# A change to a kernel

A Trainium2 kernel in raw Bass. Each change is traced through the code before it is run; then its result is given, and at the end why.

## The inputs

From the reference program:

~~~python
D_MODEL = 1024
BATCH = 1
SEQ = 128
DEPTH = 2
DEC_BATCH = 1
DEC_SEQ = 256
PAST_LEN = 128
GRID_W = 64
HEAD_DIM = 64
NA_HEADS = 4
NA_WIN_H = 8
NA_WIN_W = 16
MLA_HEADS = 6
MLA_Q_RANK = 256
MLA_KV_RANK = 128
MLA_NOPE_DIM = 64
MLA_ROPE_DIM = 32
MLA_V_DIM = 64
MLA_QK_DIM = MLA_NOPE_DIM + MLA_ROPE_DIM
SWA_HEADS = 6
SWA_KV_HEADS = 2
SWA_WINDOW = 128
ROPE_BASE = 10000.0
Q_BLOCK = 128
N_EXPERTS = 16
N_EXPERT_GROUPS = 4
EXPERTS_PER_GROUP = N_EXPERTS // N_EXPERT_GROUPS
TOP_K = 2
D_EXPERT = 512
RMS_EPS = 1e-6
N_MOD = 6
NA_IN = 3 * NA_HEADS * HEAD_DIM
MLA_IN = MLA_Q_RANK + MLA_KV_RANK + MLA_ROPE_DIM
SWA_IN = (SWA_HEADS + 2 * SWA_KV_HEADS) * HEAD_DIM
IN_WIDTH = NA_IN + MLA_IN + SWA_IN
MIX_WIDTH = NA_HEADS * HEAD_DIM + MLA_HEADS * MLA_V_DIM + SWA_HEADS * HEAD_DIM
kernel_name = "hybrid_prefix_flow_trunk_step"
~~~

The reference program's inputs, by name, type and shape:

~~~text
x_prompt: float32 [1, 128, 1024]
x_sample: float32 [1, 256, 1024]
c: float32 [1, 1024]
cache_na_k: float32 [1, 2, 128, 4, 64]
cache_na_v: float32 [1, 2, 128, 4, 64]
cache_mla_ckv: float32 [1, 2, 128, 128]
cache_mla_kpe: float32 [1, 2, 128, 32]
cache_swa_k: float32 [1, 2, 128, 2, 64]
cache_swa_v: float32 [1, 2, 128, 2, 64]
c_ctx: float32 [1024]
w_ada: float32 [2, 1024, 6144]
b_ada: float32 [2, 6144]
g_attn: float32 [2, 1024]
w_in: float32 [2, 1024, 1824]
g_mla_q: float32 [2, 256]
w_mla_qb: float32 [2, 256, 576]
g_mla_kv: float32 [2, 128]
w_mla_kvb: float32 [2, 128, 768]
na_rpb: float32 [2, 4, 15, 31]
swa_sink: float32 [2, 6]
w_out: float32 [2, 1024, 1024]
g_ffn: float32 [2, 1024]
w_router: float32 [1024, 16]
b_router: float32 [16]
w_gate: float32 [2, 16, 1024, 512]
w_up: float32 [2, 16, 1024, 512]
w_down: float32 [2, 16, 512, 1024]
g_final: float32 [1024]
~~~

## The kernel

This version passes the check below. Parts that the changes do not touch are left out, as marked.

~~~python
from contextlib import ExitStack
import numpy as np
import concourse.bass as bass
from concourse import mybir
F32 = mybir.dt.float32
F32R = mybir.dt.float32r
BF16 = mybir.dt.bfloat16
I32 = mybir.dt.int32
ALU = mybir.AluOpType
ACT = mybir.ActivationFunctionType
AX = mybir.AxisListType
P = 128
D = 1024
KT = D // P
DEPTH = 2
TP = 128
TS = 256
T = TP + TS
NT = T // P
TK = T + 128
GW = 64
GR = TS // GW
HD = 64
NAH, NWH, NWW = 4, 8, 16
MH, QR, KR, ND, RD, VD = 6, 256, 128, 64, 32, 64
QKD = ND + RD
SH, SKV = 6, 2
SWIN = 128
NE, NG, EPG, TOPK = 16, 4, 4, 2
DE = 512
EPS = 1e-6
# ... lines 32 to 37 left out
BIG = 2048.0
TW = 2 * GW
DRS = 2 * GR - 1
# ... lines 41 to 43 left out
PASSES = NT
MOE_CH = 3 * NE
# ... lines 46 to 49 left out
ADA_ALL = ADA_FIRST + ADA_ATT + ADA_ROUTE[0] + ADA_BETWEEN + ADA_ROUTE[1]
# ... lines 51 to 53 left out
STREAM = [[("in", i) for i in IN_ORDER] + [("out", i) for i in range(N_OUT)] for _ in range(DEPTH)]
# ... lines 55 to 57 left out
MOE_AT = [len(x) for x in STREAM]
LAYER_AT = [0, MOE_AT[0] + MOE_CH]
assert all((a + b) % SLOTS == 0 for a, b in zip(MOE_AT, LAYER_AT)) and LAYER_AT[1] % SLOTS == 0
PARTS = {("in", 2): 2, ("in", 3): 6, ("out", 0): 3, ("out", 1): 3}
# ... lines 62 to 69 stand in the diff
KEPT_W = CONST_W - 2 * TS
def constants():
    c = np.zeros((P, CONST_W), np.float32)
    def put(name, v, rows=slice(0, P)):
        a, w = CONST[name]
        c[rows, a:a + w] = v
    i = np.arange(P)
# ... lines 77 to 86 stand in the diff
    put("rotm", r, slice(0, QKD))
    put("iota", i[None, :] + 1)
    t = np.arange(TS)
    row, col = (t // GW).astype(np.float32), (t % GW).astype(np.float32)
    def angles(rot):
        per = rot // 2
        inv = (np.float32(10000.0) ** (-np.arange(0, per, 2, dtype=np.float32) / np.float32(per))).astype(np.float32)
        return np.concatenate([row[:, None] * inv, col[:, None] * inv], axis=-1).astype(np.float32)
    a = angles(HD)
    cs, sn = np.cos(a).T, np.sin(a).T
    put("cos", np.concatenate([cs, cs, cs, cs]))
    put("sin", np.concatenate([-sn, sn, -sn, sn]))
    a = angles(RD)
    cs, sn = np.cos(a).T, np.sin(a).T
    put("cosm", np.concatenate([cs, cs]), slice(ND, QKD))
    put("sinm", np.concatenate([-sn, sn]), slice(ND, QKD))
    q = np.arange(GW)
    start = np.clip(q - NWW // 2, 0, GW - NWW)
    ok = (q[None, :] >= start[:, None]) & (q[None, :] < start[:, None] + NWW)
    put("colmask", np.where(np.concatenate([ok, ok]), 0.0, NEG))
    qp = np.arange(P)
    kp = np.arange(TS)
    put("swamask", np.concatenate([np.where(np.abs(kp[None, :] - (qt * P + qp[:, None])) <= SWIN, 0.0, NEG)
# ... lines 110 to 116 stand in the diff
    return [rows[0]] + [j for pair in zip(rows[1:] + [None], turned) for j in pair if j]
def ada_in_step(i):
    if i % 2 or i // 2 > len(ADA_ATT):
        return []
# ... lines 121 to 125 left out
def job_order():
# ... lines 127 to 149 left out
    at, signalled, busy, where = 0, [0] * NB, [None] * NB, {}
    for j in order:
# ... lines 152 to 156 left out
        before = {busy[k] for k in taken if busy[k] is not None}
# ... lines 158 to 179 left out
    return (PIECES + KT) * l + PIECES * which
def roots_before(l, which):
    return 4 * l + 3 * which
def build(nc, A, C_dram, O):
# ... lines 184 to 193 stand in the diff
        cst = sb("cst", [P, KEPT_W])
        zT = sb("zT", [P, KT, T])
        hT = sb("hT", [P, KT, T])
        vT = sb("vT", [P, 2, P])
        modT = sb("modT", [P, DEPTH, 48, 2])
        gain = sb("gain", [P, 2, KT, 2])
# ... lines 200 to 206 stand in the diff
        st = sb("st", [P, 4, 6, 2])
        nsink = sb("nsink", [P, DEPTH, 3, 2])
        wr = sb("wr", [P, KT, NE])
# ... lines 210 to 223 stand in the diff
                at[0] = base
# ... lines 225 to 231 stand in the diff
        vecs = c3(carve(2 * P), 2)
        swaf = carve(2 * TS)
        qna = c3(carve(2 * T, 0), 2)
        kna = c3(carve(2 * TK), 2)
        vna = c3(carve(4 * NAH * HD), 4)
        kpeT = carve(TK)
        mq = c3(carve(MH * T), MH)
        mk_at = at[0]
        mk = c3(carve(MH * TK), MH)
        mv = c3(carve(4 * MH * VD), 4)
        swq = c3(carve(3 * T), 3)
# ... lines 243 to 256 left out
        sqm = c3(carve(3 * T), 3)
        cq = c3(carve(2 * T, pr_at), 2)
        ropet = c3(carve(2 * TS), 2)
        ckvT = carve(TK)
        bpad = carve(TW)
        swq_sw, swk_sw = hT[:, 3:6, 0:TS], arow[:, 0:TS]
        rows_o = hT[:, 6:8, :].rearrange("p a b -> p (a b)")[:, 0:4 * P + RD]
        grow = c3(carve(2 * D, 0), 2)
        xs_hi, xs_lo = (c3(carve(D, src=work_r), KT) for _ in range(2))
        ysb = c3(carve(2 * D), 2)
        sa = carve(DE)
# ... lines 268 to 277 stand in the diff
        assert at[0] <= 6 * D
        hrow = [grow[:, 0, :], grow[:, 1, :], carve(D, 6 * D)]
        rlog = carve(T)
        yl = carve(2 * NT * D, yl_at).rearrange("p (t k d) -> p t k d", t=NT, k=2)
        def cv(name):
            a, w = CONST[name]
            return cst[:, a:a + w]
        ident, ones = cv("ident"), cv("ones")
        hscr = nc.dram_tensor("hscr", [T, D], F32, kind="Internal").ap()
        yscr = nc.dram_tensor("yscr", [TOPK * T, D], F32, kind="Internal").ap()
        bscr = nc.dram_tensor("bscr", [DEPTH * NAH * DRS, GW * TW], F32, kind="Internal").ap()
        bmscr = nc.dram_tensor("bmscr", [P, DEPTH, 2 * NAH * TS], F32, kind="Internal").ap()
        every_bank = ctx.enter_context(nc.psum_tensor("bank", [P, 8, 512], F32))
        banks = [every_bank[:, b, :] for b in range(8)]
# ... lines 292 to 294 left out
        bS = (bA, bG, bU, bY[0])
# ... lines 296 to 335 left out
        s_rexp = sem("s_rexp")
        s_mask = sem("s_mask")
        s_counted = sem("s_counted")
        s_cnt = sem("s_cnt")
# ... lines 340 to 345 stand in the diff
        s_xt = sem("s_xt")
        s_xh = sem("s_xh")
        s_xs = sem("s_xs")
        s_hi = sem("s_hi")
        s_lo = sem("s_lo")
        s_hu = sem("s_hu")
        s_gd = sem("s_gd")
        s_gu = sem("s_gu")
        s_sg = sem("s_sg")
        s_a = sem("s_a")
        s_at = sem("s_at")
# ... lines 357 to 364 left out
        s_gf = {(l, p): [sem(f"s_g_{l}{p}{i}") for i in range(2)] for l in range(DEPTH) for p in range(1, PASSES)}
        s_scf = {(l, p): [sem(f"s_sc_{l}{p}{i}") for i in range(2)] for l in range(DEPTH) for p in range(1, PASSES)}
# ... lines 367 to 371 left out
        def wait(eng, s, v):
            if isinstance(v, int) and v <= 0:
                return
            eng.wait_ge(s, v)
# ... lines 376 to 384 left out
        def filled(j, ins):
            ins.then_inc(s_fill[JOB[j][0]], 1)
# ... lines 387 to 391 left out
        def evac(j, ins):
            ins.then_inc(s_evac[JOB[j][0]], 1)
        def read_out(eng, j):
            eng.wait_ge(s_evac[JOB[j][0]], JOB[j][1] + 1)
        class Chain:
            def __init__(self, eng, s):
                self.eng, self.s, self.n = eng, s, 0
            def __call__(self, ins):
                self.n += 1
                ins.then_inc(self.s, 1)
# ... lines 402 to 430 left out
        def chunk_no(l, p, e, kind):
            first = MOE_CH * (PASSES * l + p)
# ... lines 433 to 451 left out
        def _(sp):
# ... lines 453 to 462 left out
            for t in range(NT):
                src = A["x_prompt"][0] if t == 0 else A["x_sample"][0, (t - 1) * P:t * P, :]
                sp.dma_start(xrows[:, t, :], src).then_inc(s_x[t], 16)
            def chunk(l, k, parts):
# ... lines 467 to 473 left out
                for dst, src in parts(ring[slot][:]):
                    sp.dma_start(dst, src).then_inc(s_land[slot], 16)
# ... lines 476 to 506 left out
            for l in range(DEPTH):
# ... lines 508 to 515 left out
                def load(l, p, slot, use, w, e):
                    src = w[l, e] if isinstance(e, int) else w[l, bass.ds(e, 1)].rearrange("a p n -> (a p) n")
                    sp.dma_start(ring[slot][:], src).then_inc(moe_land(l, p, slot, 0)[0], 16)
                def stream(p):
                    n = PASSES * l + p
                    def before(slot):
# ... lines 522 to 529 left out
                    def step(i, u):
                        e = 2 * i + 1 + u
                        for kind, (w, s, back) in enumerate(((wg_d, s_gd, 1), (wu_d, s_gu, 1), (wd_d, s_y, 2))):
# ... lines 533 to 535 left out
                            elif isinstance(i, int) and i == 0:
                                sp.wait_ge((s_gd, s_gu)[slot], n * NE + 1)
# ... lines 538 to 546 left out
                    sp.wait_ge(s_gd, n * NE + NE - 1)
# ... lines 548 to 553 left out
                def skip_streams(p, many):
                    for s in s_land2:
                        wait(sp, s, 16 * (MOE_CH // SLOTS) * ((PASSES - 1) * l + p - 1))
                        for _ in range(many):
                            sp.sem_inc(s, 16 * MOE_CH // SLOTS)
# ... lines 559 to 568 left out
        def _(pe):
            mm = nc.tensor.matmul
# ... lines 571 to 615 left out
            for l in range(DEPTH):
                def ada(j, l=l):
                    kind, x, c = j[0], int(j[1]), int(j[2:])
                    if kind == "A":
                        w = arrived(pe, l, ("ada", x, c)).rearrange("p (k n) -> p k n", k=KT)
                        b = fill_begin((l, j))
                        for k in range(KT):
                            last = mm(b[32 * (k % 4):32 * (k % 4) + 32, :], sil32[:, k, :], w[:, k, :], start=(k < 4), stop=(k >= 4),
                                      skip_group_check=True)
# ... lines 625 to 726 left out
                def scores(i):
# ... lines 728 to 745 left out
                    if t > 0 and g == "swa":
                        for s in range(2):
                            last = mm(b[:, s, 0:TS], identb[:], swab[:, (t - 1) * TS:t * TS], start=False, stop=True,
                                      skip_group_check=True)
# ... lines 750 to 758 left out
                def values(i):
# ... lines 760 to 764 left out
                    if t == 0:
                        wait(pe, s_o, l * 8 + i // 3 - 1)
# ... lines 767 to 799 left out
                for k in range(KT):
                    h_ready(l, 1, k)
                    last = mm(b[32 * (k % 4):32 * (k % 4) + 32, 0:T], wr32[:, k, :], hT[:, k, :], start=(k < 4), stop=(k >= 4),
                              skip_group_check=True)
# ... lines 804 to 807 left out
                for t in range(NT):
                    last = turn_(b[:, t * P:(t + 1) * P], rlog[:, t * P:(t + 1) * P], ident)
                filled((l, "routerT"), last)
                for i in range(1, 2 * NT):
                    t, h = divmod(i, 2)
                    turn4((l, f"hr{t}{h}"), lambda k: hT[:, 4 * h + k, t * P:(t + 1) * P])
# ... lines 814 to 828 stand in the diff
                for bk in range(NB):
# ... lines 830 to 843 stand in the diff
                        for k in range(KT):
                            last = turn_(bX[k // 4][:, (k % 4) * P:(k % 4 + 1) * P], grow[:, par, k::KT], ident)
                        last.then_inc(s_xt, 1)
                    def product(outs, x_hi, x_lo, slot, m, done):
# ... lines 848 to 850 left out
                        for half, b in enumerate(outs):
                            for k in range(nk):
                                mm(b[:], x_hi[:, k, :], hi[:, k, half, :], start=(k == 0), stop=False)
                                last = mm(b[:], x_lo[:, k, :], hi[:, k, half, :], start=False, stop=False)
                        last.then_inc(s_hu, 1)
                        pe.wait_ge(s_lo, m + 1)
# ... lines 857 to 860 left out
                    def gate_up(e, slots):
                        pe.wait_ge(s_xs, n * NE + e + 1)
                        wait(pe, s_a, n * NE + e)
                        product([bG], xs_hi, xs_lo, slots[0], chunk_no(l, p, e, 0), s_gd)
                        product([bU], xs_hi, xs_lo, slots[1], chunk_no(l, p, e, 1), s_gu)
                    def down(e, slot):
                        pe.wait_ge(s_as, n * NE + e + 1)
                        wait(pe, s_ys, n * NE + e)
                        product(bY, aT_hi, aT_lo, slot, chunk_no(l, p, e + 1, 2), s_y)
                    def turn_a(e):
                        pe.wait_ge(s_a, n * NE + e + 1)
                        for k in range(4):
                            last = turn_(bA[:, k * P:(k + 1) * P], sa[:, k::4], ident)
# ... lines 874 to 883 stand in the diff
                        gate_up(e, [place(u, kind)[0] for kind in range(2)])
                        if not last:
                            tokens(e + 1, u, (g0 if u == 0 else g1) + 16 * i + 32)
                        down(e - 1, place(u, 2)[0])
# ... lines 888 to 894 left out
                    down(NE - 1, SLOTS - 1)
                experts(0)
                pe.wait_ge(s_cnt, l + 1)
# ... lines 898 to 904 stand in the diff
                done = PASSES * (l + 1)
                pe.wait_ge(s_xs, done * NE)
                pe.wait_ge(s_as, done * NE)
# ... lines 908 to 934 left out
        def _(act):
            A_ = nc.scalar.activation
            act.wait_ge(s_silx, 1)
            A_(sil[:, 1, :], sil[:, 0, :], ACT.Exp, scale=-1.0).then_inc(s_silx, 1)
            def copy(j, dst, n, rows=slice(0, P), scale=1.0):
                b = take(act, j)
                src = b[rows, 0:n]
                if len(dst.shape) == 3:
                    src = src.rearrange("p (a b) -> p a b", a=dst.shape[1])
# ... lines 944 to 966 left out
            def ada_row(l, j):
                if j[0] == "A":
                    before = ADA_ALL.index((int(j[1]), int(j[2:]))) - 1
# ... lines 970 to 973 left out
            for l in range(DEPTH):
# ... lines 975 to 1024 left out
                def exps(i):
# ... lines 1026 to 1041 left out
                    for s in range(2):
                        ins = A_(pr[(2 * i + s) % 6][:, 0:n], b[:, s], ACT.Exp, bias=st[:, r, 0, s:s + 1],
# ... lines 1044 to 1072 left out
                A_(rw[:, 0, :], rw[:, 0, :], ACT.Exp, scale=-1.0).then_inc(s_rexp, 1)
# ... lines 1074 to 1080 left out
                def experts(p):
                    n = PASSES * l + p
                    def upper(e, kind, slot, i=0, use=0):
# ... lines 1084 to 1086 left out
                        if not (isinstance(e, int) and e == 0):
                            act.wait_ge(s_hu, m - 1)
                            act.wait_ge(s_lo, m - 1)
                        A_(w_hi[:, slot % 2, :], ring[slot][:], ACT.Copy).then_inc(s_hi, 1)
                    def tokens_upper(e):
                        act.wait_ge(s_xt, n * NE + e + 1)
                        wait(act, s_gu, n * NE + e)
                        A_(xs_hi[:, 0:4, :], bX[0][:].rearrange("p (k s) -> p k s", k=4), ACT.Copy)
                        A_(xs_hi[:, 4:8, :], bX[1][:].rearrange("p (k s) -> p k s", k=4), ACT.Copy).then_inc(s_xh, 1)
                    def silu(e):
                        act.wait_ge(s_gd, n * NE + e + 1)
                        wait(act, s_at, n * NE + e)
                        A_(sa, bG[:], ACT.Silu).then_inc(s_sg, 1)
                    def turned_upper(e):
                        act.wait_ge(s_at, n * NE + e + 1)
                        wait(act, s_y, n * NE + e)
                        A_(aT_hi, bA[:].rearrange("p (k s) -> p k s", k=4), ACT.Copy).then_inc(s_ah, 1)
                    def rows_out(e, par, stored):
                        act.wait_ge(s_y, n * NE + e + 1)
                        wait(act, scatters(l, p)[0][par], stored)
                        A_(ysb[:, par, 0:512], bY[0][:], ACT.Copy)
                        A_(ysb[:, par, 512:1024], bY[1][:], ACT.Copy).then_inc(s_ys, 1)
                    wait(act, s_y, n * NE)
# ... lines 1110 to 1142 left out
                def skip_experts(p, many):
                    act.wait_ge(s_ys, NE * (PASSES * l + p))
# ... lines 1145 to 1149 left out
                act.wait_ge(s_further, (PASSES - 1) * (l + 1))
                for t in range(NT):
                    act.dma_start(yl[:, t], yscr.rearrange("(k t p) d -> t p k d", k=TOPK, p=P)[t]).then_inc(s_yl[t], 16)
# ... lines 1153 to 1157 left out
        @block.vector
        def _(v):
            tt, ts, stt, tc = (nc.vector.tensor_tensor, nc.vector.tensor_scalar, nc.vector.scalar_tensor_tensor,
                               nc.vector.tensor_copy)
# ... lines 1162 to 1167 stand in the diff
                b = take(v, name)
                evac(name, tc(vT[:, i, 0:n], b[:, 0:n]))
            read_out(v, "vecB")
            tc(sil[:, 0, :], vT[:, 1, 0:16]).then_inc(s_silx, 1)
            v.wait_ge(s_silx, 2)
            chain(ts(sil[:, 2, :], sil[:, 1, :], 1.0, None, ALU.add))
            chain(nc.vector.reciprocal(sil[:, 1, :], sil[:, 2, :]))
            nc.vector.memset(sil32[:, :, 2:32], 0.0)
            tt(sil32[:, :, 0:2].rearrange("p k c -> p c k"), sil[:, 0, :].rearrange("p (c k) -> p c k", c=2),
               sil[:, 1, :].rearrange("p (c k) -> p c k", c=2), ALU.mult).then_inc(s_sil, 1)
# ... lines 1178 to 1182 left out
            def rsqrt(j, nfeat):
# ... lines 1184 to 1188 left out
                x, y, t1, t2, xh = ns[:, 0, :], ns[:, 1, :], ns[:, 2, :], ns[:, 3, :], ns[:, 5, :]
                ins = ts(x, b[:, 0:NT], 1.0 / nfeat, EPS, ALU.mult, ALU.add)
# ... lines 1191 to 1198 left out
                for i in range(3):
                    chain(tt(t1, y, y, ALU.mult))
                    chain(tt(t2, t1, xh, ALU.mult))
                    ins = stt(y, t2, 1.5, y, ALU.add, ALU.mult)
                    if i < 2:
                        chain(ins)
                ins.then_inc(s_root, 1)
# ... lines 1206 to 1220 left out
            def normalise(j, l, which):
                b = take(v, j)
                def modulate(k):
                    for cond in range(2):
                        x = hT[:, k, sel(cond)]
                        ins = ts(x, x, gain[:, which, k, cond:cond + 1], modT[:, l, 24 * which + k, cond:cond + 1],
                                 ALU.mult, ALU.add)
                    ins.then_inc(s_hv, 1)
                for k in range(KT):
                    ins = tt(hT[:, k, :], zT[:, k, :], b[:, 0:T], ALU.mult)
# ... lines 1231 to 1233 left out
                    elif k % 2 == 0:
                        ins.then_inc(s_xn, 1)
# ... lines 1236 to 1239 left out
            def normalise_last(j):
                b = take(v, j)
                for k in range(KT):
                    ins = stt(hT[:, k, :], zT[:, k, :], vT[:, 1, 16 + k:17 + k], b[:, 0:T], ALU.mult, ALU.mult)
                    if k == KT // 2 - 1:
                        ins.then_inc(s_hv, 1)
                evac(j, ins)
            for l in range(DEPTH):
# ... lines 1248 to 1256 left out
                for i in range(2):
                    b = take(v, (l, f"cq{i}"))
                    ins = tc(cq[:, i, :], b[:, 0:T])
# ... lines 1260 to 1263 left out
                tt(sqm[:, 0:2, :], cq, cq, ALU.mult).then_inc(s_sqm, 1)
# ... lines 1265 to 1267 left out
                tt(sqm[:, 2, :], ckvT[:, 0:T], ckvT[:, 0:T], ALU.mult).then_inc(s_sqm, 1)
# ... lines 1269 to 1273 left out
                for i in range(2):
                    ins = stt(cq[:, i, :], cq[:, i, :], vT[:, 1, 24 + 2 * l + i:25 + 2 * l + i], b[:, 0:T], ALU.mult, ALU.mult)
# ... lines 1276 to 1289 left out
                sw, mla = ("cos", "sin"), ("cosm", "sinm")
# ... lines 1291 to 1299 left out
                rope((l, "rkp"), kpeT[mr, TP:T], lambda b: b[mr, 0:TS], mla, mr, ropet[mr, 1, :]).then_inc(s_kr, 1)
# ... lines 1301 to 1311 left out
                def top(i):
# ... lines 1313 to 1316 left out
                    if pair < 2 and t > 0:
                        v.wait_ge(s_bm, 16 * (l + 1))
                        first = (t - 1) * NAH + 2 * pair
                        chain(tt(b[:, :, 0:TS], b[:, :, 0:TS], bm[:, first:first + 2, :], ALU.add))
                    ins = nc.vector.tensor_reduce(st[:, r, 0, :], b, AX.X, ALU.max, negate=True)
                    if pair >= 5:
                        chain(ins)
                        chain(tt(st[:, r, 0, :], st[:, r, 0, :], nsink[:, l, pair - 5, :], ALU.min))
                        ins = tt(st[:, r, 2, :], st[:, r, 0, :], nsink[:, l, pair - 5, :], ALU.subtract)
                    ins.then_inc(s_max, 1)
                def norm(i):
# ... lines 1328 to 1337 left out
                    for s in range(2):
                        x = pr[(2 * i + s) % 6][:, 0:n]
                        ts(x, x, st[:, r, 4, s:s + 1], None, ALU.mult).then_inc(s_nrm, 1)
# ... lines 1341 to 1355 left out
                def add_squares(n):
# ... lines 1357 to 1359 left out
                    tt(sq_sum, sq_sum, sq_new[n % 2], ALU.add).then_inc(s_sqadd, 1)
                for n in range(KT):
                    b = take(v, (l, f"op{n}"))
                    for cond in range(2):
                        x = zT[:, n, sel(cond)]
                        ins = stt(x, b[:, sel(cond)], modT[:, l, 16 + n, cond:cond + 1], x, ALU.mult, ALU.add)
# ... lines 1366 to 1376 left out
                R = [rw[:, i, :] for i in range(12)]
                def g4(x):
                    return x.rearrange("p (g e) -> p g e", e=EPG)
                def te(x):
                    return x.rearrange("p (t e) -> p t e", t=NT)
                def spread4(x, which):
                    y = g4(x)
                    return (y.unsqueeze(2) if which == "i" else y.unsqueeze(3)).to_broadcast([P, y.shape[1], EPG, EPG])
                before = cv("before").rearrange("p (j i) -> p j i", j=EPG)
# ... lines 1386 to 1395 left out
                evac((l, "routerT"), nc.vector.tensor_reduce(
                    te(R[0]), b[:, 0:T].rearrange("p (t g r) -> p t r g", t=NT, g=4)[:, :, 0:NE, :], AX.X, ALU.add))
                v.wait_ge(s_rexp, l + 1)
                chain(ts(R[1], R[0], 1.0, None, ALU.add))
                chain(nc.vector.reciprocal(R[2], R[1]))
                chain(tt(te(R[3]), te(R[2]), brt[:].unsqueeze(1).to_broadcast([P, NT, NE]), ALU.add))
                beaten(R[3], R[5], NT * NG)
                chain(ts(R[5], R[5], TOPK - 0.5, None, ALU.is_lt))
                chain(tt(R[6], R[3], R[5], ALU.mult))
# ... lines 1405 to 1457 stand in the diff
                        tt(ring_r[slot][:], ring[slot][:], w_hi[:, slot % 2, :].bitcast(F32), ALU.subtract).then_inc(s_lo, 1)
                    def tokens_rest(e):
                        v.wait_ge(s_xh, n * NE + e + 1)
                        for h in range(2):
                            ins = tt(xs_lo[:, 4 * h:4 * h + 4, :], bX[h][:].rearrange("p (k s) -> p k s", k=4),
                                     xs_hi[:, 4 * h:4 * h + 4, :].bitcast(F32), ALU.subtract)
                        ins.then_inc(s_xs, 1)
                    def activate(e, par):
                        tc(gcol[:, par:par + 1], gsl[:, e:e + 1] if isinstance(e, int) else gsl[:, bass.ds(e, 1)]).then_inc(s_gcol, 1)
                        v.wait_ge(s_gcol, n * NE + e + 1)
                        v.wait_ge(s_gu, n * NE + e + 1)
                        v.wait_ge(s_sg, n * NE + e + 1)
                        stt(sa, bU[:], gcol[:, par:par + 1], sa, ALU.mult, ALU.mult).then_inc(s_a, 1)
# ... lines 1471 to 1484 stand in the diff
                    rest(1, 0, place(0, 0)[0])
                    turned_rest(0)
                    rest(1, 1, place(0, 1)[0])
# ... lines 1488 to 1505 left out
                experts(0)
                v.wait_ge(s_cnt, l + 1)
                most = v.value_load(cnti[0:1, 0:1], min_val=0, max_val=T)
# ... lines 1509 to 1515 stand in the diff
                def add_rows(t):
                    v.wait_ge(s_yl[t], 16 * (l + 1))
                    tt(yl[:, t, 0, :], yl[:, t, 0, :], yl[:, t, 1, :], ALU.add).then_inc(s_ysum, 1)
# ... lines 1519 to 1521 left out
                for t in range(NT):
                    cond = 1 if t == 0 else 0
                    for h in range(2):
# ... lines 1525 to 1529 left out
                        for k in range(4):
                            x = zT[:, 4 * h + k, t * P:(t + 1) * P]
                            ins = stt(x, b[:, k * P:(k + 1) * P], modT[:, l, 40 + 4 * h + k, cond:cond + 1], x, ALU.mult, ALU.add)
# ... lines 1533 to 1540 left out
        def _(g):
# ... lines 1542 to 1545 left out
            for l in range(DEPTH):
                g.dma_start(sinks[:, l, :], A["swa_sink"][l:l + 1, :].to_broadcast([P, SH])).then_inc(s_bs, 16)
            g.dma_start(brt[:], A["b_router"].rearrange("(o e) -> o e", o=1).to_broadcast([P, NE])).then_inc(s_bs, 16)
# ... lines 1549 to 1553 left out
            def masked_bias(l):
                for qr in range(GR):
                    for h in range(NAH):
                        src = bass.AP(bscr.tensor, ((l * NAH + h) * DRS + GR - 1 - qr) * GW * TW + GW - 1,
                                      [[TW - 1, GW], [GW * TW, GR], [1, GW]])
                        dst = bm_made[GW * (qr % 2):GW * (qr % 2 + 1), NAH * (qr // 2) + h, :]
                        g.dma_start(dst.rearrange("p (r c) -> p r c", r=GR), src).then_inc(s_bmd, 16)
                g.wait_ge(s_bmd, 16 * GR * NAH * (l + 1))
                b3 = bm_made.rearrange("p h (r c) -> p (h r) c", c=GW)
                nc.gpsimd.tensor_tensor(b3, b3, cv("colmask").unsqueeze(1).to_broadcast([P, 2 * NAH * GR, GW]), ALU.add)\
# ... lines 1564 to 1567 left out
            for l in range(DEPTH):
# ... lines 1569 to 1572 left out
                for dst, src in ((cnk, A["cache_na_k"][0, l].rearrange("t h d -> t (h d)")), (cck, A["cache_mla_ckv"][0, l]),
# ... lines 1574 to 1576 left out
                    g.dma_start(dst, src).then_inc(s_cache, 16)
# ... lines 1578 to 1588 left out
                nc.gpsimd.tensor_copy(mk[ND:QKD, :, :], kpeT[ND:QKD, :].unsqueeze(1).to_broadcast([RD, MH, TK])).then_inc(s_kpr, 1)
                read_out(g, (l, "rows2"))
                for name, src in (("new_na_k", rows_o[:, 0:2 * P]), ("new_mla_ckv", rows_o[:, 2 * P:3 * P]),
# ... lines 1592 to 1596 left out
                    g.dma_start(dst, src).then_inc(s_store, 16)
                g.wait_ge(s_bs, 16 * 4)
                g.wait_ge(s_o, 8 * (l + 1))
                nc.gpsimd.memset(wr32[:, :, NE:32], 0.0).then_inc(s_wr, 1)
                nc.gpsimd.tensor_copy(wr32[:, :, 0:NE], wr[:]).then_inc(s_wr, 1)
# ... lines 1602 to 1604 left out
                def experts(p):
                    n = PASSES * l + p
                    for e in range(-2, NE + 2):
                        if e + 2 < NE:
# ... lines 1609 to 1620 stand in the diff
                most = g.value_load(cnti[0:1, 0:1], min_val=0, max_val=T)
                def experts_and_scatters(p):
                    experts(p)
                    for k in range(2):
# ... lines 1625 to 1651 left out
~~~

## The check

Each version is built for the chip and then run in the instruction-level simulator with its race detector on. The run must end, and the outputs must be finite and agree with the reference within bounds. A version can fail by a data race, a semaphore race, a deadlock, NaN or inf, wrong values, a read of memory that it has not written, or a refusal by the build. The simulator fills memory that was never written with NaN and refuses most reads of bytes that still belong to an earlier tile. The race detector takes semaphore waits and drains, with what follows from them, as order. Queue order serves between TensorE's matmuls and transposes, except in the row-tile case below; on another engine it does not order a compute instruction's write after an earlier compute instruction's read, whatever the distance. It also counts as data races, when nothing orders them, two engines on one PSUM bank and 32-partition quadrant, reads included; two matmuls from different row tiles of one tiling mode into one bank and quadrant; and two Pool instructions in which different Q7 cores both read or both write the same 16 partitions, the cores being counted from each operand's start partition. A wait on an engine's compute instruction covers its earlier compute instructions. Most reads of SBUF or PSUM bytes last written under another tensor's name are refused, padding included.

## Change 1, to the kernel above

~~~diff
--- before.py
+++ after.py
@@ -62,8 +62,8 @@
 NB = 6
 CONST = {}
 _at = 0
-for _n, _w in (("ident", P), ("ones", P), ("tri", P), ("rot", P), ("rotm", QKD), ("iota", P), ("cos", TS), ("sin", TS),
-               ("cosm", TS), ("sinm", TS), ("colmask", GW), ("before", 16), ("tokid", NT), ("swamask", 2 * TS)):
+for _n, _w in (("ident", P), ("ones", P), ("tri", P), ("rotm", QKD), ("iota", P), ("cos", TS), ("sin", TS),
+               ("cosm", TS), ("sinm", TS), ("colmask", GW), ("before", 16), ("tokid", 2 * NT), ("swamask", 2 * TS)):
     CONST[_n] = (_at, _w)
     _at += _w
 CONST_W = _at
@@ -77,10 +77,6 @@
     put("ident", np.eye(P))
     put("ones", 1.0)
     put("tri", (i[:, None] < i[None, :]))
-    sw = (i // HD) * HD + (i % HD + HD // 2) % HD
-    r = np.zeros((P, P))
-    r[sw, i] = 1
-    put("rot", r)
     r = np.zeros((QKD, QKD))
     j = np.arange(RD)
     r[ND + (j + RD // 2) % RD, ND + j] = 1
@@ -110,7 +106,7 @@
                                    for qt in range(2)], axis=1))
     e = np.arange(EPG)
     put("before", np.tile((e[None, :] < e[:, None]).astype(np.float32).reshape(1, 16), (P, 1)))
-    put("tokid", i[:, None] + P * np.arange(NT)[None, :] - BIG)
+    put("tokid", np.stack(np.broadcast_arrays(i[:, None], P * np.arange(NT)[None, :] - BIG), axis=-1).reshape(P, 2 * NT))
     return c
 def ada_jobs(chunks):
     rows, turned = [f"A{x}{c}" for x, c in chunks], [f"B{x}{c}" for x, c in chunks]
@@ -184,10 +180,14 @@
     with ExitStack() as ctx:
         def sb(name, shape, dt=F32):
             return ctx.enter_context(nc.sbuf_tensor(name, shape, dt))
-        def both(name, shape):
+        def both(name, shape, halves=False):
             with ExitStack() as first:
                 plain = first.enter_context(nc.sbuf_tensor(name, shape, F32))
-            return plain, sb(name + "_r", shape, F32R)
+            if not halves:
+                return plain, sb(name + "_r", shape, F32R)
+            with ExitStack() as first:
+                rounded = first.enter_context(nc.sbuf_tensor(name + "_r", shape, F32R))
+            return plain, rounded, sb(name + "_h", shape[:-1] + [2 * shape[-1]], BF16)
         def sem(name):
             return ctx.enter_context(nc.semaphore(name))
         ring, ring_r = zip(*(both(f"ring{i}", [P, CW]) for i in range(SLOTS)))
@@ -200,7 +200,7 @@
         sil = sb("sil", [P, 3, 16])
         sil32 = sb("sil32", [P, KT, 32])
         arow = sb("arow", [P, 512])
-        identb = sb("identb", [P, P], BF16)
+        identb, onesb, trib, iotab = (sb(name, [P, P], BF16) for name in ("identb", "onesb", "trib", "iotab"))
         swab = sb("swab", [P, 2 * TS], BF16)
         sinks = sb("sinks", [P, DEPTH, SH])
         ns = sb("ns", [P, 6, NT])
@@ -210,14 +210,14 @@
         brt = sb("brt", [P, NE])
         cnt = sb("cnt", [P, 4])
         cnti = sb("cnti", [P, 2], I32)
-        idxg = sb("idxg", [P, NE], I32)
-        idxs = sb("idxs", [P, NE], I32)
+        idx = sb("idx", [P, NE, 2], I32)
+        slotf = sb("slotf", [P, EPG, 2])
         gsl = sb("gsl", [P, NE])
         gcol = sb("gcol", [P, 2])
         wqb = sb("wqb", [P, 2, MH * QKD])
         wkvb = sb("wkvb", [P, MH * (ND + VD)])
         WORK = 16384
-        work, work_r = both("work", [P, WORK])
+        work, work_r, work_h = both("work", [P, WORK], halves=True)
         at = [0]
         def carve(n, base=None, src=work):
             if base is not None:
@@ -225,7 +225,7 @@
             a = at[0]
             at[0] += n
             assert at[0] <= WORK, at[0]
-            return src[:, a:a + n]
+            return src[:, 2 * a:2 * at[0]] if src is work_h else src[:, a:a + n]
         def c3(v, a):
             return v.rearrange("p (a b) -> p a b", a=a)
         xrows = c3(carve(NT * D, 0), NT)
@@ -268,10 +268,11 @@
         aT_hi, aT_lo = (c3(carve(DE, src=work_r), 4) for _ in range(2))
         yl_at = at[0]
         w_hi = c3(carve(2 * CW, src=work_r), 2)
-        vals = carve(NT * NE * 4, src=work_r).rearrange("p (t e c) -> p t e c", t=NT, e=NE)
+        vals = carve(NT * NE * 7 // 2, src=work_h).rearrange("p (t e c) -> p t e c", t=NT, e=NE)
+        maskh, rankh = (carve(NT * NE // 2, src=work_h) for _ in range(2))
         rank = carve(NT * NE)
-        wr32 = c3(carve(KT * 32), KT)
-        onehot = carve(2 * NT * EPG * P, 2 * D, work_r).rearrange("p (b t e s) -> p b t e s", b=2, t=NT, e=EPG)
+        wr32 = c3(carve(KT * 32, 2 * D), KT)
+        onehot = carve(NG * NT * EPG * P // 2, 2 * D, work_h).rearrange("p (b t e s) -> p b t e s", b=NG, t=NT, e=EPG)
         rw = c3(carve(12 * 48), 12)
         cmp1 = carve(192).rearrange("p (g j i) -> p g j i", j=4, i=4)
         cmp2 = carve(192).rearrange("p (g j i) -> p g j i", j=4, i=4)
@@ -340,6 +341,9 @@
         s_oneh = sem("s_oneh")
         s_slotp = sem("s_slotp")
         s_slot = sem("s_slot")
+        s_wts = sem("s_wts")
+        s_slotw = sem("s_slotw")
+        s_gsl = sem("s_gsl")
         s_gcol = sem("s_gcol")
         s_rest = sem("s_rest")
         s_g = [sem(f"s_g{i}") for i in range(2)]
@@ -814,15 +818,15 @@
                 for j in route[3:5]:
                     ada(j)
                 pe.wait_ge(s_mask, l + 1)
-                m = rw[:, 4, :].rearrange("p (t e) -> p t e", t=NT)
+                m = maskh.rearrange("p (t e) -> p t e", t=NT)
                 b = fill_begin((l, "rank"))
                 for t in range(NT):
                     for t2 in range(t):
-                        mm(b[:, t * NE:(t + 1) * NE], ones, m[:, t2, :], start=(t2 == 0), stop=False)
-                    last = mm(b[:, t * NE:(t + 1) * NE], cv("tri"), m[:, t, :], start=(t == 0), stop=True)
+                        mm(b[:, t * NE:(t + 1) * NE], onesb[:], m[:, t2, :], start=(t2 == 0), stop=False)
+                    last = mm(b[:, t * NE:(t + 1) * NE], trib[:], m[:, t, :], start=(t == 0), stop=True)
                 filled((l, "rank"), last)
                 for t in range(NT):
-                    last = mm(banks[7][:, 0:NE], ones, m[:, t, :], start=(t == 0), stop=(t == NT - 1))
+                    last = mm(banks[7][:, 0:NE], onesb[:], m[:, t, :], start=(t == 0), stop=(t == NT - 1))
                 last.then_inc(s_counted, 1)
                 for j in route[5:]:
                     ada(j)
@@ -830,14 +834,21 @@
                     pe.wait_ge(s_evac[bk], sum(JOB[j][0] == bk for j in LIST[:LIST.index((l, "y00") if l else (1, BETWEEN[0]))]))
                 def experts(p):
                     n = PASSES * l + p
+                    def by_slot(q, at_, what, n_):
+                        for t in range(NT):
+                            for e in range(EPG):
+                                c = at_ + e * n_
+                                last = mm(bS[q][:, c:c + n_], onehot[:, q, t, e, :], vals[:, t, q * EPG + e, what:what + n_],
+                                          start=(t == 0 and e == 0), stop=(t == NT - 1), skip_group_check=True)
+                        return last
                     for q in range(NG):
                         pe.wait_ge(s_oneh, n * NG + q + 1)
-                        for t in range(NT):
-                            for e in range(EPG):
-                                c = e * 4
-                                last = mm(bS[q][:, c:c + 4], onehot[:, q % 2, t, e, :], vals[:, t, q * EPG + e, :],
-                                          start=(t == 0 and e == 0), stop=(t == NT - 1), skip_group_check=True)
-                        last.then_inc(s_slotp, 1)
+                        by_slot(q, 0, 0, 4).then_inc(s_slotp, 1)
+                    pe.wait_ge(s_wts, l + 1)
+                    for q in range(NG):
+                        pe.wait_ge(s_slot, n * NG + q + 1)
+                        last = by_slot(q, 16, 4, 3)
+                    last.then_inc(s_slotw, 1)
                     def tokens(e, par, land):
                         pe.wait_ge(gathers(l, p)[0][par], land)
                         wait(pe, s_xs, n * NE + e)
@@ -874,10 +885,9 @@
                         last.then_inc(s_at, 1)
                     g0, g1 = gathers(l, p)[1]
                     tokens(0, 0, g0 + 16)
-                    pe.wait_ge(s_slot, NG * n + 3)
+                    pe.wait_ge(s_gsl, n + 1)
                     gate_up(0, (0, 1))
                     tokens(1, 1, g1 + 16)
-                    pe.wait_ge(s_slot, NG * (n + 1))
                     turn_a(0)
                     def step(i, u, last=False):
                         e = 2 * i + 1 + u
@@ -898,7 +908,7 @@
                 most = pe.value_load(cnti[0:1, 0:1], min_val=0, max_val=T)
                 def skip_experts(p, many):
                     pe.wait_ge(s_y, NE * (PASSES * l + p))
-                    for s, k in ((s_slotp, NG), (s_xt, NE), (s_hu, MOE_CH), (s_gd, NE), (s_gu, NE), (s_at, NE),
+                    for s, k in ((s_slotp, NG), (s_slotw, 1), (s_xt, NE), (s_hu, MOE_CH), (s_gd, NE), (s_gu, NE), (s_at, NE),
                                  (s_y, NE)):
                         pe.sem_inc(s, many * k)
                 further_passes(pe, most, experts, skip_experts)
@@ -1162,6 +1172,9 @@
             chain = Chain(v, s_chainv)
             v.wait_ge(s_const, 16)
             tc(identb[:], ident)
+            tc(onesb[:], ones)
+            tc(trib[:], cv("tri"))
+            tc(iotab[:], cv("iota"))
             v.wait_ge(s_swaf, 16)
             tc(swab[:], swaf)
             for name, i, n in (("vecA", 0, P), ("vecB", 1, 30)):
@@ -1405,53 +1418,66 @@
                 chain(nc.vector.tensor_reduce(R[7][:, 0:NT * NG], g4(R[6]), AX.X, ALU.add))
                 beaten(R[7][:, 0:NT * NG], R[8][:, 0:NT * NG], NT)
                 chain(ts(R[8][:, 0:NT * NG], R[8][:, 0:NT * NG], 0.5, None, ALU.is_lt))
-                tt(g4(R[4]), g4(R[5]), R[8][:, 0:NT * NG].unsqueeze(2).to_broadcast([P, NT * NG, EPG]), ALU.mult)\
+                tid = cv("tokid").rearrange("p (t c) -> p t c", c=2)
+                tc(vals[:, :, :, 0:2], tid.unsqueeze(2).to_broadcast([P, NT, NE, 2]))
+                tc(vals[:, :, :, 2], tid[:, :, 0:1].to_broadcast([P, NT, NE]))
+                tt(g4(maskh), g4(R[5]), R[8][:, 0:NT * NG].unsqueeze(2).to_broadcast([P, NT * NG, EPG]), ALU.mult)\
                     .then_inc(s_mask, 1)
                 for j in route[3:5]:
                     ada(l, j)
                 v.wait_ge(s_mask, l + 1)
-                chain(tt(R[6], R[2], R[4], ALU.mult))
-                chain(nc.vector.tensor_reduce(R[9][:, 0:NT], te(R[6]), AX.X, ALU.add))
-                chain(nc.vector.reciprocal(R[9][:, 4:4 + NT], R[9][:, 0:NT]))
-                chain(tt(te(R[6]), te(R[6]), R[9][:, 4:4 + NT].unsqueeze(2).to_broadcast([P, NT, NE]), ALU.mult))
-                chain(tc(vals[:, :, :, 2], te(R[6])))
-                tt(vals[:, :, :, 3], te(R[6]), vals[:, :, :, 2].bitcast(F32), ALU.subtract)
-                chain(tt(cmp1, spread4(R[4], "i"), before.unsqueeze(1).to_broadcast([P, NT * NG, EPG, EPG]), ALU.mult))
+                chain(tt(cmp1, spread4(maskh, "i"), before.unsqueeze(1).to_broadcast([P, NT * NG, EPG, EPG]), ALU.mult))
                 chain(nc.vector.tensor_reduce(g4(R[10]), cmp1, AX.X, ALU.add))
-                chain(ts(R[10], R[10], float(T), None, ALU.mult))
-                tid = cv("tokid").unsqueeze(2).to_broadcast([P, NT, NE])
-                tc(vals[:, :, :, 0], tid)
-                chain(tt(vals[:, :, :, 1], te(R[10]), tid, ALU.add))
+                chain(stt(vals[:, :, :, 3], te(R[10]), float(T), tid[:, :, 1:2].to_broadcast([P, NT, NE]), ALU.mult, ALU.add))
                 b = take(v, (l, "rank"))
-                evac((l, "rank"), stt(rank, b[:, 0:NT * NE], 1.0, R[4], ALU.add, ALU.mult))
+                stt(rankh, b[:, 0:NT * NE], 1.0, maskh, ALU.add, ALU.mult)
+                evac((l, "rank"), stt(rank, b[:, 0:NT * NE], 1.0, maskh, ALU.add, ALU.mult))
                 for j in route[5:]:
                     ada(l, j)
                 read_out(v, (l, "rank"))
+                def weights():
+                    chain(tt(R[6], R[2], maskh, ALU.mult))
+                    chain(nc.vector.tensor_reduce(R[9][:, 0:NT], te(R[6]), AX.X, ALU.add))
+                    chain(nc.vector.reciprocal(R[9][:, 4:4 + NT], R[9][:, 0:NT]))
+                    chain(tt(te(R[6]), te(R[6]), R[9][:, 4:4 + NT].unsqueeze(2).to_broadcast([P, NT, NE]), ALU.mult))
+                    chain(tc(vals[:, :, :, 4], te(R[6])))
+                    chain(tt(te(R[7]), te(R[6]), vals[:, :, :, 4], ALU.subtract))
+                    chain(tc(vals[:, :, :, 5], te(R[7])))
+                    tt(vals[:, :, :, 6], te(R[7]), vals[:, :, :, 5], ALU.subtract).then_inc(s_wts, 1)
                 def experts(p):
                     n = PASSES * l + p
                     if p:
                         ts(rank, rank, -float(P), None, ALU.add).then_inc(s_rest, 1)
                         v.wait_ge(s_rest, (PASSES - 1) * l + p)
+                        chain(tc(rankh, rank))
                         v.wait_ge(s_y, n * NE)
                         for k in range(2):
                             v.wait_ge(gathers(l, p - 1)[0][k], gathers(l, p - 1)[1][k] + G_PASS[k])
                             v.wait_ge(scatters(l, p - 1)[0][k], scatters(l, p - 1)[1] + SC_PASS)
-                    rk = te(rank)
+                    rk = te(rankh)
                     def slots(q):
                         v.wait_ge(s_slotp, NG * n + q + 1)
-                        sl = bS[q][:, 0:4 * EPG].rearrange("p (e c) -> p e c", c=4)
-                        c = slice(EPG * q, EPG * (q + 1))
-                        ts(idxg[:, c], sl[:, :, 0], BIG, None, ALU.add)
-                        ts(idxs[:, c], sl[:, :, 1], BIG, None, ALU.add)
-                        nc.vector.tensor_reduce(gsl[:, c], sl[:, :, 2:4], AX.X, ALU.add).then_inc(s_slot, 1)
+                        wait(v, s_slot, NG * n + q)
+                        pairs = bS[q][:, 0:4 * EPG].rearrange("p (e c b) -> p e c b", e=EPG, c=2)
+                        chain(nc.vector.tensor_reduce(slotf[:], pairs, AX.X, ALU.add))
+                        ts(idx[:, EPG * q:EPG * (q + 1), :], slotf[:], BIG, None, ALU.add).then_inc(s_slot, 1)
+                    def gate_weights():
+                        v.wait_ge(s_slotw, n + 1)
+                        for q in range(NG):
+                            sl = bS[q][:, 16:16 + 3 * EPG].rearrange("p (e c) -> p e c", c=3)
+                            ins = nc.vector.tensor_reduce(gsl[:, EPG * q:EPG * (q + 1)], sl, AX.X, ALU.add)
+                        ins.then_inc(s_gsl, 1)
                     for q in range(NG):
                         if q >= 2:
                             slots(q - 2)
                         for t in range(NT):
-                            ins = tt(onehot[:, q % 2, t], cv("iota").unsqueeze(1).to_broadcast([P, EPG, P]),
+                            ins = tt(onehot[:, q, t], iotab[:].unsqueeze(1).to_broadcast([P, EPG, P]),
                                      rk[:, t, q * EPG:(q + 1) * EPG].unsqueeze(2).to_broadcast([P, EPG, P]), ALU.is_equal)
                         ins.then_inc(s_oneh, 1)
                     slots(NG - 2)
+                    slots(NG - 1)
+                    if p == 0:
+                        weights()
                     def rest(e, kind, slot):
                         m = chunk_no(l, p, e, kind)
                         v.wait_ge(s_hi, m + 1)
@@ -1471,14 +1497,14 @@
                     def turned_rest(e):
                         v.wait_ge(s_ah, n * NE + e + 1)
                         tt(aT_lo, bA[:].rearrange("p (k s) -> p k s", k=4), aT_hi.bitcast(F32), ALU.subtract).then_inc(s_as, 1)
+                    gate_weights()
                     rest(0, 0, 0)
-                    slots(NG - 1)
                     tokens_rest(0)
                     if p == 0:
                         v.wait_ge(s_counted, l + 1)
                         chain(nc.vector.tensor_reduce(cnt[:, 0:1], banks[7][:, 0:NE], AX.X, ALU.max))
                         tc(cnti[:, 0:1], cnt[:, 0:1]).then_inc(s_cnt, 1)
-                    v.wait_ge(s_slot, NG * (n + 1))
+                    v.wait_ge(s_gsl, n + 1)
                     rest(0, 1, 1)
                     activate(0, 0)
                     tokens_rest(1)
@@ -1509,7 +1535,7 @@
                 def skip_experts(p, many):
                     v.wait_ge(s_lo, MOE_CH * (PASSES * l + p))
                     v.wait_ge(s_as, NE * (PASSES * l + p))
-                    for s, k in ((s_rest, 1), (s_oneh, NG), (s_slot, NG), (s_gcol, NE), (s_xs, NE), (s_lo, MOE_CH),
+                    for s, k in ((s_rest, 1), (s_oneh, NG), (s_slot, NG), (s_gsl, 1), (s_gcol, NE), (s_xs, NE), (s_lo, MOE_CH),
                                  (s_a, NE), (s_as, NE)):
                         v.sem_inc(s, many * k)
                 further_passes(v, most, experts, skip_experts)
@@ -1609,12 +1635,12 @@
                             g.wait_ge(s_slot, NG * n + min((e + 2) // EPG, NG - 1) + 1)
                             wait(g, s_xt, n * NE + max(e + 1, 0))
                             g.indirect_dma_start(grow[:, e % 2, :], None, hscr,
-                                                 bass.IndirectOffsetOnAxis(ap=idxg[:, e + 2:e + 3], axis=0),
+                                                 bass.IndirectOffsetOnAxis(ap=idx[:, e + 2, 0:1], axis=0),
                                                  bounds_check=bound_h, oob_is_err=False).then_inc(gathers(l, p)[0][e % 2], 16)
                         if e < 2:
                             continue
                         g.wait_ge(s_ys, n * NE + e - 1)
-                        g.indirect_dma_start(yscr, bass.IndirectOffsetOnAxis(ap=idxs[:, e - 2:e - 1], axis=0), ysb[:, e % 2, :], None,
+                        g.indirect_dma_start(yscr, bass.IndirectOffsetOnAxis(ap=idx[:, e - 2, 1:2], axis=0), ysb[:, e % 2, :], None,
                                              bounds_check=bound_y, oob_is_err=False).then_inc(scatters(l, p)[0][e % 2], 16)
                 experts(0)
                 g.wait_ge(s_cnt, l + 1)
~~~

### Trace

1. The diff in order.
 - Constants: `rot` goes, `tokid` widens from 3 to 6 columns of pairs (i, 128t-2048).
 - `both` gains a third alias, `work_h` (BF16, 2*WORK elements).
 - New `onesb`, `trib`, `iotab` (bf16), merged `idx`, and `slotf`.
 - Carves: `vals` is 7 bf16 wide, `maskh` and `rankh` are new, `wr32` moves to 2*D, `onehot` has four bf16 buffers.
 - Semaphores `s_wts`, `s_slotw`, `s_gsl` are added.
 - TensorE: bf16 rank and count matmuls, `by_slot` twice per bank, new waits, skip list.
 - VectorE: bf16 copies, `maskh`, split ids, `weights()`, new `slots`, `gate_weights`, skip list.
 - Pool: DMA offsets come from `idx`.

2. Carving. `grow` takes 0..2048, `xs_hi` 2048..3072, `xs_lo` 3072..4096, `ysb` 4096..6144, `sa` 6144..6656, `aT_hi` and `aT_lo` to 7680. This assumes the hidden CW is 4096, so `w_hi` ends at 15872. `vals` is 3*16*7 = 336 bf16 = 168 words, to 16040. `maskh` and `rankh` are 24 words each, to 16088; `rank` reaches 16136, under 16384. `onehot` is 4*3*4*128 = 6144 bf16 = 3072 words, 2048..5120, the old extent. `rw`, `cmp1`, `cmp2` therefore still end at 6080, under 6*D. The slice `src[:, 2 * a:2 * at[0]]` gives exactly these counts.

3. Names. Are bytes read under a name other than the writer's? `vals`, `maskh`, `rankh`, `onehot` are all written and read through `work_h`; TensorE's old `rw[:, 4, :]` became `maskh`. `rank` stays in `work`. `cv("tokid")` is read by its new pair layout only. No mixed read appears.

4. Does the moved `wr32` (2048..2304) land on live data? `qna` is 0..768, `kna` 768..1792, `vna` 1792..2816, so it covers `vna[:, 1]`. Pool writes after `g.wait_ge(s_o, 8 * (l + 1))`; TensorE's own `wait(pe, s_o, l * 8 + i // 3 - 1)` shows eight heads-pairs per layer, so the value reads are over. Block 0, the likely source of the prompt's stored V, ends at 2048. The hidden carves of lines 243 to 256 could place scratch there; the printed lines show none. `onehot` overwrites `wr32` later, after VectorE has taken `routerT`, which TensorE fills after the router matmuls. The printed lines order both sides.

5. Values in bf16. i is at most 127. 128t-2048 is -2048, -1920, -1792; with the second choice adding 384 it is -1664, -1536, -1408, all multiples of 128 with few significant bits, thus exact. The pair sum gives token-2048, and `BIG` restores it. An empty slot gives 2048, past both bounds (384 and 768 rows). `rankh` rounds above 256, yet `iotab` only spans 1..128; later passes do `rank - 128` in fp32 and then `chain(tc(rankh, rank))`. A masked entry is 0 or negative and matches nothing. The gate weight is split into three bf16 pieces, about 24 bits. The ranks accumulate in fp32 PSUM. All `tensor_reduce` outputs are fp32 (`slotf`, `gsl`, `R[10]`), so no low-precision sum arises.

6. PSUM bits with two `by_slot` passes in one bank. Pass one starts at t=0, e=0 and fills columns 0..15. Pass two starts again in the same bank, columns 16..27. The Trainium skill's PSUM page says that `first_mm` clears the bits of the whole bank but not the data; columns 0..15 are complete and already consumed. For e=1..3 the bits are clear, so t=0 overwrites and t=1, 2 add. For q=3 the last columns are 25..27.

7. Bank conflict: can pass two write bS[q] while VectorE reads it? TensorE waits `s_slot, n * NG + q + 1`, which comes from the `ts` after the chained reduce that reads the bank. Then `gate_weights` waits `s_slotw, n + 1`, incremented by the last matmul of q=3. `gate_up(0)` writes bG and bU after `s_gsl, n + 1`, set after all four reads; `turn_a` and `down` follow it. The removed waits on `s_slot` at NG*n+3 and NG*(n+1) are thus covered.

8. Deadlock, n=0. VectorE: one-hot 0, 1, then slots(0), one-hot 2, slots(1), one-hot 3, slots(2), slots(3), weights, gate_weights. TensorE: four first passes on `s_oneh` 1..4, then `s_wts` 1, then `s_slot` 1..4, then `s_slotw` 1. Each wait points to earlier work. tokens(0) needs a gather needing `s_slot` 1. ACT's `upper` precedes `rest(0, 0, 0)` and depends on neither. No cycle.

9. `onehot` overlaps `xs_hi`, `xs_lo` and `ysb[0]`, and is now read longer. `tokens_upper` waits `s_xt, n * NE + 1`, from a TensorE turn issued after pass two; a wait on it covers the earlier matmuls. `xs_lo` follows `s_xh`. `weights()` reads R[2] and R[6] at 5120 and up, inside `ysb[1]`, and precedes VectorE's work that leads to any `s_y`. At pass p the `s_y` and scatter waits precede the new one-hots.

10. Same-engine hazards. `slotf` is rewritten only after `wait(v, s_slot, NG * n + q)`, covering the previous `ts` read. `vals` columns 0..2 are unchained but precede `maskh`, whose `s_mask` VectorE awaits. Both `stt` reads of the rank bank precede the evacuation signal, and `read_out` holds the one-hots. `vals` columns 4..6 are written after `s_slotp` for all four groups, so TensorE's reads of columns 0..3 are over. `rankh` is rewritten after the previous pass's `s_slotp` waits, which cover its one-hot readers.

11. Skips and layers. TensorE adds `s_slotw` one per skipped pass and VectorE adds `s_gsl` one, matching PASSES*l+p. `s_wts` rises once per layer at p=0, matching `l + 1`. `idx` is rewritten at pass p after gather and scatter completions of p-1.

12. Legality and space. `idx[:, e + 2, 0:1]` is [P, 1], int32. Patterns use at most partition plus three dims, as `[P, NT, NE, 2]`. bf16 operands need 2-byte starts, which odd columns satisfy. SBUF gains 768 bytes for three tables and 32 for `slotf`, and loses 500 in `cst`; SLOTS is hidden, so no total forms. A remaining use of `cv("rot")` in hidden lines cannot be excluded; no printed line uses it.

13. Forecast: no printed line yields a failure. The riskiest access is the second `by_slot` into a bank VectorE has just read, closed by `pe.wait_ge(s_slot, n * NG + q + 1)` and then `s_gsl`. The remaining doubt is hidden carves under `wr32` and the space total. The version should pass.

Verdict before the run: it passes the check (chance of passing: 82 in 100).

### Result

The version deadlocked.

~~~text
DeadlockException: Deadlock detected!
simulate(): machine quiescent with 25 timeline(s) still parked — deadlock:
  core 0 I-10897: parked on SemWait { wait: SyncWait { sync_type: semaphore, id: 106, ant_name: Some("s_chainv"), wait_mode: sem_ge_imm, wait_value: Some(160), wait_reg: None }, receive_overhead_ns: 7 }
  core 0 I-12543: parked on SemWait { wait: SyncWait { sync_type: semaphore, id: 218, ant_name: Some("s_evac5"), wait_mode: sem_ge_imm, wait_value: Some(23), wait_reg: None }, receive_overhead_ns: 8 }
  core 0 I-385: parked on SemWait { wait: SyncWait { sync_type: semaphore, id: 212, ant_name: Some("s_fill5"), wait_mode: sem_ge_imm, wait_value: Some(19), wait_reg: None }, receive_overhead_ns: 0 }
[cut]
~~~

## Trying a fix

The first parked wait wants `s_chainv` at 160. That is VectorE's `Chain` semaphore; the `s_evac5` 23 and `s_fill5` 19 waits are likely its followers (the list is cut). `Chain` raises `self.n` while the kernel is built, so each traced call counts even if its pass is skipped at run time. Change 1 put `chain(tc(rankh, rank))` and the chained `tensor_reduce` of `slots` into `experts(p)`: 1 + NG = 5 per later pass, 10 for two. Before, printed chains there ran only at `p == 0`. VectorE's `skip_experts` never adds them, so the next chain likely waits for increments that never come. Left-out lines prevent recounting 160. The skip list must supply `1 + NG` per pass, as for its other semaphores. `weights` and the count run at `p == 0` only.

~~~diff
--- before.py
+++ after.py
@@ -1536,5 +1536,5 @@
                     v.wait_ge(s_lo, MOE_CH * (PASSES * l + p))
                     v.wait_ge(s_as, NE * (PASSES * l + p))
-                    for s, k in ((s_rest, 1), (s_oneh, NG), (s_slot, NG), (s_gsl, 1), (s_gcol, NE), (s_xs, NE), (s_lo, MOE_CH),
+                    for s, k in ((s_chainv, 1 + NG), (s_rest, 1), (s_oneh, NG), (s_slot, NG), (s_gsl, 1), (s_gcol, NE), (s_xs, NE), (s_lo, MOE_CH),
                                  (s_a, NE), (s_as, NE)):
                         v.sem_inc(s, many * k)
~~~

A skipped pass now raises `s_chainv` by the five increments that its traced body counts, so later chains meet their targets on either branch. The increment comes from VectorE after its earlier chain waits, likely inside each `Chain` call, so it should not race. The risks are a chain in the left-out lines of `experts`, which would make five too few, and a fault in the second layer that the deadlock hid. Space is unchanged. Passing is likely. Chance of passing: 84 in 100.

The patched version passed the check.

The pass confirms that skipped passes lacked VectorE's chain increments; the patched version was not run on a chip. The patch cures the fault: the skip path now supplies what the built thresholds count, with no added wait and no part of the change given up. That each `Chain` call waits, and that left-out lines of `experts` hold no chain, were guesses at left-out lines.

## Why change 1 failed

A skipped branch must make up every increment that later thresholds count. The rule comes from the code: `self.n += 1` runs when a call is traced, while `ins.then_inc(self.s, 1)` signals only if the instruction executes. Before the change, the later-pass update of `rank` signalled `s_rest`, which `skip_experts` supplies. A chip would hang too, since the Trainium skill's hang page names an unsatisfiable semaphore wait as a usual cause of kernel hangs; not run.

The trace in hindsight. Step 11 stopped short. The counts that it gives hold, but it checked "Skips and layers" only for the new names, `s_slotw`, `s_gsl` and `s_wts`, and passed over an existing semaphore that had gained increments inside a skippable pass. Step 10 passed over the count of both chained instructions, and step 8 ran only n=0, where nothing is skipped.

The sign was a contrast in the printed code. In the passing kernel the printed `chain` call within `experts` stands under `if p == 0:`, whereas the diff puts `chain(...)` in `slots(q)` and under `if p:`, and VectorE's `skip_experts` has no `s_chainv`.

Step 13's forecast that no printed line yields a failure was false. Its named risk, the second `by_slot` in a bank, was not what failed; the patched version leaves that order in place.

To carry over. When a change adds a counted increment, including one hidden in a helper such as `chain`, inside a pass that can be skipped at run time, check that the skip path supplies it. Count existing semaphores as well as new ones, and trace a skipped pass into the next layer.
